# Feed-forward down projection: how the first addend of the first weight sums for steps 3 to 10 reaches its `act` place, and the Scalar, Pool and Vector handshake around it

A Trainium2 kernel in raw Bass, reviewed for correctness before it was run.

## The reference

~~~python
import math
import jax
import jax.numpy as jnp
from jax import lax
import numpy as np
D_MODEL = 1024
BATCH = 1
SEQ = 512
DEPTH = 4
N_MIXERS = 3
N_HEADS = 16
HEAD_DIM = 64
Q_DIM = N_HEADS * HEAD_DIM
N_KV_HEADS = 4
GQA_GROUP = N_HEADS // N_KV_HEADS
WINDOW = 128
BLOCK = 128
GMLP_WIDTH = D_MODEL
GMLP_CHUNK = 128
GMLP_GROUPS = 8
GMLP_GROUP_DIM = GMLP_WIDTH // GMLP_GROUPS
KV_RANK = 128
IDX_HEADS = 8
IDX_DIM = 64
TOPK_MAX = 256
REL_BUCKETS = 32
REL_MAX_DIST = 128
D_FF = 2816
CONV_WIDTH = 3
EPS = 1e-6
SWA_IN = (N_HEADS + 2 * N_KV_HEADS) * HEAD_DIM
DSA_SPLITS = (Q_DIM, Q_DIM + KV_RANK, Q_DIM + KV_RANK + IDX_HEADS * IDX_DIM, Q_DIM + KV_RANK + IDX_HEADS * IDX_DIM + IDX_DIM)
DSA_IN = DSA_SPLITS[3] + IDX_HEADS
kernel_name = 'hybrid_swa_gmlp_dsa_convffn'
def rms_norm(x, g):
    xf = x.astype(jnp.float32)
    y = xf * lax.rsqrt(jnp.mean(xf * xf, axis=-1, keepdims=True) + EPS)
    return (y * g.astype(jnp.float32)).astype(x.dtype)
def layer_norm(x, g, b):
    xf = x.astype(jnp.float32)
    mu = jnp.mean(xf, axis=-1, keepdims=True)
    var = jnp.mean(jnp.square(xf - mu), axis=-1, keepdims=True)
    y = (xf - mu) * lax.rsqrt(var + EPS) * g.astype(jnp.float32) + b.astype(jnp.float32)
    return y.astype(x.dtype)
def rel_bucket(dist):
    max_exact = REL_BUCKETS // 2
    d = jnp.maximum(dist, 0)
    df = jnp.maximum(d, 1).astype(jnp.float32)
    large = max_exact + (jnp.log(df / max_exact) / math.log(REL_MAX_DIST / max_exact) * (REL_BUCKETS - max_exact)).astype(jnp.int32)
    large = jnp.minimum(large, REL_BUCKETS - 1)
    return jnp.where(d < max_exact, d, large)
def to_blocks(t):
    b, s = t.shape[:2]
    return jnp.moveaxis(t.reshape((b, s // BLOCK, BLOCK) + t.shape[2:]), 1, 0)
def from_blocks(t):
    nb, b = t.shape[:2]
    return jnp.moveaxis(t, 0, 1).reshape((b, nb * BLOCK) + t.shape[3:])
def swa_sink_attention(x, w_in, sinks, w_out, rel_bias):
    b, s, _ = x.shape
    nb = s // BLOCK
    q, k, v = jnp.split(x @ w_in, [Q_DIM, Q_DIM + N_KV_HEADS * HEAD_DIM], axis=-1)
    q = q.reshape(b, s, N_KV_HEADS, GQA_GROUP, HEAD_DIM)
    def with_prev(t):
        t = t.reshape(b, nb, BLOCK, N_KV_HEADS, HEAD_DIM)
        prev = jnp.pad(t, ((0, 0), (1, 0), (0, 0), (0, 0), (0, 0)))[:, :-1]
        return jnp.moveaxis(jnp.concatenate([prev, t], axis=2), 1, 0)
    kw, vw = with_prev(k), with_prev(v)
    q_pos = jnp.arange(BLOCK)[:, None] + BLOCK
    k_pos = jnp.arange(2 * BLOCK)[None, :]
    dist = q_pos - k_pos
    band = (dist >= 0) & (dist < WINDOW)
    first = (jnp.arange(nb) == 0)[:, None, None]
    mask = band[None] & ~(first & (k_pos < BLOCK)[None])
    bias = rel_bias[rel_bucket(dist)].astype(jnp.float32)
    bias = bias.reshape(BLOCK, 2 * BLOCK, N_KV_HEADS, GQA_GROUP).transpose(2, 3, 0, 1)
    sink = sinks.astype(jnp.float32).reshape(N_KV_HEADS, GQA_GROUP)[..., None, None]
    scale = HEAD_DIM ** -0.5
    def block_attn(args):
        qb, kb, vb, mb = args
        sc = jnp.einsum('bqkgd,bskd->bkgqs', qb, kb).astype(jnp.float32) * scale + bias
        sc = jnp.where(mb, sc, -jnp.inf)
        m = jnp.maximum(jnp.max(sc, axis=-1, keepdims=True), sink)
        p = jnp.exp(sc - m)
        p = p / (jnp.sum(p, axis=-1, keepdims=True) + jnp.exp(sink - m))
        return jnp.einsum('bkgqs,bskd->bqkgd', p.astype(vb.dtype), vb)
    o = lax.map(block_attn, (to_blocks(q), kw, vw, mask))
    return from_blocks(o).reshape(b, s, Q_DIM) @ w_out
def chunked_gmlp(x, w_in, ln_g, ln_b, w_s, b_s, w_out):
    b, s, _ = x.shape
    nc = s // GMLP_CHUNK
    u, v = jnp.split(jax.nn.gelu(x @ w_in), 2, axis=-1)
    v = layer_norm(v, ln_g, ln_b).reshape(b, nc, GMLP_CHUNK, GMLP_GROUPS, GMLP_GROUP_DIM)
    causal = jnp.tril(jnp.ones((GMLP_CHUNK, GMLP_CHUNK), dtype=bool))
    ws = jnp.where(causal, w_s, jnp.zeros_like(w_s))
    mixed = jnp.einsum('gts,bnsgc->bntgc', ws, v) + b_s.T[:, :, None]
    return (u * mixed.reshape(b, s, GMLP_WIDTH)) @ w_out
def dsa_attention(x, w_in, kv_norm_g, kidx_norm_g, w_uk, w_uv, w_out, rel_bias):
    b, s, _ = x.shape
    top_k = min(TOPK_MAX, s // 4)
    q, c_kv, q_idx, k_idx, w_idx = jnp.split(x @ w_in, list(DSA_SPLITS), axis=-1)
    q = q.reshape(b, s, N_HEADS, HEAD_DIM)
    c_kv = rms_norm(c_kv, kv_norm_g)
    q_abs = jnp.einsum('bshd,rhd->bshr', q, w_uk)
    q_idx = q_idx.reshape(b, s, IDX_HEADS, IDX_DIM)
    k_idx = rms_norm(k_idx, kidx_norm_g)
    w_idx = w_idx * (IDX_HEADS ** -0.5 * IDX_DIM ** -0.5)
    key_pos = jnp.arange(s)
    scale = HEAD_DIM ** -0.5
    def block(args):
        n, qa, qi, wi = args
        q_pos = n * BLOCK + jnp.arange(BLOCK)
        sc = jax.nn.relu(jnp.einsum('bqhd,bsd->bqhs', qi, k_idx))
        sc = jnp.einsum('bqh,bqhs->bqs', wi, sc).astype(jnp.float32)
        sc = jnp.where(key_pos[None, :] <= q_pos[:, None], sc, -jnp.inf)
        _, idx = lax.top_k(sc, top_k)
        c_sel = jax.vmap(lambda c, i: c[i])(c_kv, idx)
        dist = q_pos[None, :, None] - idx
        bias = jnp.moveaxis(rel_bias[rel_bucket(dist)], -1, 1).astype(jnp.float32)
        logits = jnp.einsum('bqhr,bqkr->bhqk', qa, c_sel).astype(jnp.float32) * scale + bias
        logits = jnp.where((dist >= 0)[:, None], logits, -jnp.inf)
        p = jax.nn.softmax(logits, axis=-1).astype(c_sel.dtype)
        return jnp.einsum('bhqk,bqkr->bqhr', p, c_sel)
    nb = s // BLOCK
    o_lat = from_blocks(lax.map(block, (jnp.arange(nb), to_blocks(q_abs), to_blocks(q_idx), to_blocks(w_idx))))
    o = jnp.einsum('bshr,rhd->bshd', o_lat, w_uv).reshape(b, s, Q_DIM)
    return o @ w_out
def conv_ffn(x, w_up, conv_w, conv_b, w_down):
    h = x @ w_up
    ch = h.shape[-1]
    h = lax.conv_general_dilated(h, conv_w[:, None, :], window_strides=(1,), padding=((CONV_WIDTH - 1, 0),), dimension_numbers=('NWC', 'WIO', 'NWC'), feature_group_count=ch) + conv_b
    gate, val = jnp.split(h, 2, axis=-1)
    return (jax.nn.silu(gate) * val) @ w_down
def setup_inputs(seed: int = 0) -> dict:
    key = jax.random.key(seed)
    ks = list(jax.random.split(key, 128))
    def nrm(shape, scale):
        return jax.random.normal(ks.pop(), shape, jnp.float32) * scale
    def gain(n):
        return 1.0 + nrm((n,), 0.02)
    inp = {}
    inp['x'] = nrm((BATCH, SEQ, D_MODEL), 1.0)
    inp['rel_bias'] = nrm((REL_BUCKETS, N_HEADS), 0.5)
    for i in range(DEPTH):
        p = 'l%d_' % i
        inp[p + 'norm_pre_mix'] = gain(D_MODEL)
        inp[p + 'norm_post_mix'] = gain(D_MODEL)
        kind = i % N_MIXERS
        if kind == 0:
            inp[p + 'attn_w_in'] = nrm((D_MODEL, SWA_IN), D_MODEL ** -0.5)
            inp[p + 'attn_sinks'] = nrm((N_HEADS,), 0.5)
            inp[p + 'attn_w_out'] = nrm((Q_DIM, D_MODEL), Q_DIM ** -0.5)
        elif kind == 1:
            inp[p + 'gmlp_w_in'] = nrm((D_MODEL, 2 * GMLP_WIDTH), D_MODEL ** -0.5)
            inp[p + 'gmlp_ln_g'] = gain(GMLP_WIDTH)
            inp[p + 'gmlp_ln_b'] = nrm((GMLP_WIDTH,), 0.02)
            inp[p + 'gmlp_w_s'] = nrm((GMLP_GROUPS, GMLP_CHUNK, GMLP_CHUNK), GMLP_CHUNK ** -0.5)
            inp[p + 'gmlp_b_s'] = 1.0 + nrm((GMLP_GROUPS, GMLP_CHUNK), 0.02)
            inp[p + 'gmlp_w_out'] = nrm((GMLP_WIDTH, D_MODEL), GMLP_WIDTH ** -0.5)
        else:
            inp[p + 'dsa_w_in'] = nrm((D_MODEL, DSA_IN), D_MODEL ** -0.5)
            inp[p + 'dsa_kv_norm'] = gain(KV_RANK)
            inp[p + 'dsa_kidx_norm'] = gain(IDX_DIM)
            inp[p + 'dsa_w_uk'] = nrm((KV_RANK, N_HEADS, HEAD_DIM), KV_RANK ** -0.5)
            inp[p + 'dsa_w_uv'] = nrm((KV_RANK, N_HEADS, HEAD_DIM), KV_RANK ** -0.5)
            inp[p + 'dsa_w_out'] = nrm((Q_DIM, D_MODEL), Q_DIM ** -0.5)
        inp[p + 'norm_pre_ffn'] = gain(D_MODEL)
        inp[p + 'norm_post_ffn'] = gain(D_MODEL)
        inp[p + 'ffn_w_up'] = nrm((D_MODEL, 2 * D_FF), D_MODEL ** -0.5)
        inp[p + 'ffn_conv_w'] = nrm((CONV_WIDTH, 2 * D_FF), CONV_WIDTH ** -0.5)
        inp[p + 'ffn_conv_b'] = nrm((2 * D_FF,), 0.02)
        inp[p + 'ffn_w_down'] = nrm((D_FF, D_MODEL), D_FF ** -0.5)
    return inp
def reference(x, rel_bias,
              l0_norm_pre_mix, l0_norm_post_mix, l0_attn_w_in, l0_attn_sinks, l0_attn_w_out,
              l0_norm_pre_ffn, l0_norm_post_ffn, l0_ffn_w_up, l0_ffn_conv_w, l0_ffn_conv_b, l0_ffn_w_down,
              l1_norm_pre_mix, l1_norm_post_mix, l1_gmlp_w_in, l1_gmlp_ln_g, l1_gmlp_ln_b, l1_gmlp_w_s, l1_gmlp_b_s, l1_gmlp_w_out,
              l1_norm_pre_ffn, l1_norm_post_ffn, l1_ffn_w_up, l1_ffn_conv_w, l1_ffn_conv_b, l1_ffn_w_down,
              l2_norm_pre_mix, l2_norm_post_mix, l2_dsa_w_in, l2_dsa_kv_norm, l2_dsa_kidx_norm, l2_dsa_w_uk, l2_dsa_w_uv, l2_dsa_w_out,
              l2_norm_pre_ffn, l2_norm_post_ffn, l2_ffn_w_up, l2_ffn_conv_w, l2_ffn_conv_b, l2_ffn_w_down,
              l3_norm_pre_mix, l3_norm_post_mix, l3_attn_w_in, l3_attn_sinks, l3_attn_w_out,
              l3_norm_pre_ffn, l3_norm_post_ffn, l3_ffn_w_up, l3_ffn_conv_w, l3_ffn_conv_b, l3_ffn_w_down):
    mixers = [
        (l0_attn_w_in, l0_attn_sinks, l0_attn_w_out),
        (l1_gmlp_w_in, l1_gmlp_ln_g, l1_gmlp_ln_b, l1_gmlp_w_s, l1_gmlp_b_s, l1_gmlp_w_out),
        (l2_dsa_w_in, l2_dsa_kv_norm, l2_dsa_kidx_norm, l2_dsa_w_uk, l2_dsa_w_uv, l2_dsa_w_out),
        (l3_attn_w_in, l3_attn_sinks, l3_attn_w_out),
    ]
    norms = [
        (l0_norm_pre_mix, l0_norm_post_mix, l0_norm_pre_ffn, l0_norm_post_ffn),
        (l1_norm_pre_mix, l1_norm_post_mix, l1_norm_pre_ffn, l1_norm_post_ffn),
        (l2_norm_pre_mix, l2_norm_post_mix, l2_norm_pre_ffn, l2_norm_post_ffn),
        (l3_norm_pre_mix, l3_norm_post_mix, l3_norm_pre_ffn, l3_norm_post_ffn),
    ]
    ffns = [
        (l0_ffn_w_up, l0_ffn_conv_w, l0_ffn_conv_b, l0_ffn_w_down),
        (l1_ffn_w_up, l1_ffn_conv_w, l1_ffn_conv_b, l1_ffn_w_down),
        (l2_ffn_w_up, l2_ffn_conv_w, l2_ffn_conv_b, l2_ffn_w_down),
        (l3_ffn_w_up, l3_ffn_conv_w, l3_ffn_conv_b, l3_ffn_w_down),
    ]
    for i in range(DEPTH):
        pre_mix, post_mix, pre_ffn, post_ffn = norms[i]
        h = rms_norm(x, pre_mix)
        kind = i % N_MIXERS
        if kind == 0:
            m = swa_sink_attention(h, *mixers[i], rel_bias)
        elif kind == 1:
            m = chunked_gmlp(h, *mixers[i])
        else:
            m = dsa_attention(h, *mixers[i], rel_bias)
        x = x + rms_norm(m, post_mix)
        x = x + rms_norm(conv_ffn(rms_norm(x, pre_ffn), *ffns[i]), post_ffn)
    return x
_drawn_inputs = setup_inputs
def setup_inputs(seed=0):
    import zlib
    import numpy as np
    out = dict(_drawn_inputs(seed))
    spreads = {}
    factors = {'l0_attn_sinks': 2.736,
     'l1_gmlp_ln_g': 3.302,
     'l1_gmlp_ln_b': 3.334,
     'l1_gmlp_b_s': 2.727,
     'l1_norm_post_ffn': 2.734,
     'l2_norm_post_mix': 5.353,
     'l2_dsa_kv_norm': 5.234,
     'l2_norm_pre_ffn': 5.07,
     'l2_norm_post_ffn': 7.042,
     'l2_ffn_conv_b': 4.846,
     'l3_norm_pre_mix': 6.759,
     'l3_norm_post_mix': 31.069,
     'l3_attn_sinks': 50.724,
     'l3_norm_pre_ffn': 22.154,
     'l3_norm_post_ffn': 42.908,
     'l3_ffn_conv_b': 21.685}
    for name, (base, spread) in spreads.items():
        noise = np.random.default_rng([zlib.crc32(name.encode()), seed]).standard_normal(out[name].shape)
        drawn = base * np.exp(spread * noise) if base else spread * noise
        out[name] = jnp.asarray(drawn.astype(out[name].dtype))
    for name, factor in factors.items():
        out[name] = (out[name] * factor).astype(out[name].dtype)
    return out
~~~

## The kernel before

This version passed the check below.

Parts that the change does not touch are left out, as marked.

~~~python
import math
from contextlib import ExitStack
import numpy as np
import concourse.bass as bass
from concourse import mybir
P = 128
D = 1024
SEQ = 512
DEPTH = 4
KT = D // P
TT = SEQ // P
HEADS = 16
HD = 64
KV_HEADS = 4
PAIRS = HEADS // 2
FF = 2816
FFT = FF // P
GROUPS = 8
IDX_HEADS = 8
IDX_IN = P + HD + IDX_HEADS
TOPK = 128
BUCKETS = 32
MAX_DIST = 128
EPS = 1e-6
RING = 4
RAW = 4
AHEAD = RING
KINDS = [i % 3 for i in range(DEPTH)]
IN_SLABS = {0: 12, 1: 16, 2: 16}
OUT_SLABS = D // P
UP_SLABS = 2 * FFT
FAST, FAST_END = 4, 18
FASTS = (FAST_END - FAST) // 2
PARTS = "a11", "x1", "x2", "x3", "x4"
STEPS = FFT // 2
DOWN_SLOTS = FFT + 2 * STEPS
LAYER_SLABS = [IN_SLABS[k] + OUT_SLABS + UP_SLABS + DOWN_SLOTS for k in KINDS]
BASE = [sum(LAYER_SLABS[:i]) for i in range(DEPTH)]
DOWN = [b + n - DOWN_SLOTS for b, n in zip(BASE, LAYER_SLABS)]
SLABS = sum(LAYER_SLABS)
UNITS = PAIRS * TT
DOUBLES = UNITS // 2
ATT = {0: 0, 2: 1, 3: 2}
MASKED = -1.0e30
FUTURE = -1.0e38
TAKEN = -3.0e38
REV = 384
# ... lines 48 to 61 left out
def build(nc, slabs, x_in, gains, conv, sinks, rel_bias, onehot, wsT, ln_g, ln_b, b_s, kv_g, kidx_g, out):
    f32, f32r, bf16 = mybir.dt.float32, mybir.dt.float32r, mybir.dt.bfloat16
    ALU = mybir.AluOpType
    ACT = mybir.ActivationFunctionType
    AX = mybir.AxisListType
    bias_dram = [nc.dram_tensor(f"bias_dram{t}", [P, HEADS, 2 * P], f32, kind="Internal").ap() for t in range(2)]
    x_dram = nc.dram_tensor("x_dram", [TT, P, D], f32, kind="Internal").ap()
    bias_rows = nc.dram_tensor("bias_rows", [HEADS, 2 * REV], f32, kind="Internal").ap()
    with ExitStack() as ctx:
        def sb(name, shape, dt=f32):
            return ctx.enter_context(nc.sbuf_tensor(name, shape, dt))
        def sem(name):
            return ctx.enter_context(nc.semaphore(name))
        raw = sb("raw", [P, RAW, D])
        w_hi = sb("w_hi", [P, RING, D], f32r)
        w_lo = sb("w_lo", [P, RING, D], f32r)
# ... lines 78 to 123 left out
        ps = ctx.enter_context(nc.psum_tensor("ps", [P, 8, SEQ], f32))
        raw_in = [sem(f"raw_in{r}") for r in range(RAW)]
        hi_made = sem("hi_made")
        lo_made = sem("lo_made")
# ... lines 128 to 184 left out
        up_c = sem("up_c")
        t1_first = sem("t1_first")
        t1_in = sem("t1_in")
        op_hi = sem("op_hi")
        op_lo = sem("op_lo")
        t1_hi = sem("t1_hi")
        t1_lo = sem("t1_lo")
# ... lines 192 to 262 left out
        K_AT, Q_AT, QI_AT, SC_AT, KI_AT = 8, 16, 0, 4, 7
        WS = act[:, 8:10, :].rearrange("p a (g t) -> p (a g) t", t=P)
        LNG = act[:, 10:12, :]
        LNB = act[:, 12:14, :]
        BS = act[:, 14:16, :].rearrange("p a (g t) -> p (a g) t", t=P)
        U_AT = 16
        EXTRA = 3
        AFTER_POOL = {}
# ... lines 271 to 273 left out
        EARLY = 4
        HALVED = [2 * L for L in range(1, DEPTH) if KINDS[L] == 2]
        SQUARES = TT + 2 * TT * (2 * DEPTH - 1) + TT - 1 + len(HALVED)
        def half_squares(k):
            return TT + 2 * TT * (k - 1) + 4 + HALVED.index(k)
        EARLY_TILES = {}
# ... lines 280 to 298 left out
        def made(c):
            return loaded(c) - sum(up_slab(L, q, e) <= c for L in range(DEPTH) for q in range(FAST, FAST_END, 2) for e in range(2))
        def raw_slot(c):
            return (loaded(c) - 1) % RAW
        def raw_count(c):
            return 16 * ((loaded(c) - 1) // RAW + 1)
        def dram(c):
            L = max(i for i in range(DEPTH) if BASE[i] <= c)
# ... lines 307 to 329 left out
        HALF = SEQ // 2
# ... lines 331 to 334 left out
        def pa_place(j):
            return flat_vbuf[:, SEQ * j:SEQ * (j + 1)] if j < 8 else flat_bias[:, SEQ * (j - 8):SEQ * (j - 7)]
        def t1_place(j):
            return act[:, {0: 22, 1: 23, 2: 1}.get(j, 2 * j), :]
        EARLY_OPS = 3
        T1_DMA = 3
        def t_count(L, j, n):
            steps = STEPS * L + j
            return 3 * steps + T1_DMA * L + min(j, T1_DMA) + (n if j < T1_DMA else n - 1)
        def t1_count(L, j):
            return 16 * ((STEPS - T1_DMA) * L + j - T1_DMA + 1)
        def op_parts(j):
# ... lines 347 to 375 left out
        def part_source(L, q, name):
            row2, row1 = raw_slot(up_slab(L, q)), raw_slot(up_slab(L, q, 1))
            return {"a11": raw[:, row1, :], "x1": raw[:, row2, :], "x2": sum_place(),
                    "x3": raw[:, row1, 0:SEQ], "x4": raw[:, row1, SEQ:D]}[name]
        def part_places(L, q, name):
            if name in ("x2", "x3"):
# ... lines 382 to 399 left out
        IN_PLACES = (0, 0), (0, 1), (1, 1), (1, 0)
# ... lines 401 to 415 left out
        AT_OUT = 6
        AT_LAG, AT_VALUES_LAG = 3, 4
        AT_SET = 10 * P
        flat_act = act.rearrange("p a b -> p (a b)")
        AT_A_HI = {2 * c + 6: c for c in range(OUT_SLABS)}
        AT_A_LO = {2 * c + 7: c for c in range(OUT_SLABS)}
        AT_FILL = {DOUBLES: (0, (0, 1)), DOUBLES + 1: (0, (2, 3)), DOUBLES + 2: (1, (0, 1)), DOUBLES + 3: (1, (2, 3))}
        AT_LAST_QUERY = {0: range(0, 3), 1: range(3, 6), 2: range(6, KT)}
# ... lines 424 to 433 left out
        IDX_STEPS = (TT - 1) * IDX_HEADS // 2
        CHOOSING = slice(P, SEQ)
        IDX_FILL = {1: ((4, 2, 6),), 3: ((4, 6, 8), (5, 0, 2)), 5: ((5, 2, 4),), 8: ((5, 4, 8),)}
# ... lines 437 to 439 left out
        SW_Q, SW_OUT, SW_PT = 4, 6, 7
# ... lines 441 to 470 left out
        def _(sp):
# ... lines 472 to 476 left out
            for r in range(RAW):
                sp.dma_start(raw[:, r, :], slabs[r]).then_inc(raw_in[r], 16)
            load_x(2)
            load_x(3)
            for s in range(2):
                sp.dma_start(sink_sb[:, s, :], sinks[s].partition_broadcast(P)).then_inc(sinks_in, 16)
            def ring(c, i=0):
                sp.wait_ge(lo_made, 4 * i + (made(c) - RAW))
                sp.dma_start(raw[:, raw_slot(c), :], slabs[4 * i + dram(c)]).then_inc(raw_in[raw_slot(c)], 16)
            def ring_slabs(first, end):
                loops = (end - first) // RAW
# ... lines 488 to 500 left out
            for L, kind in enumerate(KINDS):
# ... lines 502 to 523 left out
                for q in range(FAST, FAST_END + 2, 2):
                    for e in range(2):
# ... lines 526 to 531 left out
                        else:
                            sp.wait_ge(part_lo_made["x1"], fast(L, q - 2) + 1)
                            sp.wait_ge(up_x2, fast(L, q - 2) + 1)
                            sp.wait_ge(up_x3, fast(L, q - 2) + 1)
                        sp.dma_start(raw[:, raw_slot(c), :], slabs[dram(c)]).then_inc(raw_in[raw_slot(c)], 16)
                    if q < FAST_END:
                        for e in range(2):
                            c = up_slab(L, q + 1, e)
                            sp.wait_ge(lo_made, made(c - RAW))
                            sp.dma_start(raw[:, raw_slot(c), :], slabs[dram(c)]).then_inc(raw_in[raw_slot(c)], 16)
                ring_slabs(up_slab(L, FAST_END + 1), DOWN[L] + FFT)
                for j in range(STEPS):
# ... lines 544 to 550 left out
        def _(pool):
# ... lines 552 to 565 left out
                                   pattern=[[0, HEADS], [-1, P]], channel_multiplier=1).then_inc(bias_ready, 1)
            def swa_probs(L):
                s, a = ATT[L] // 2, ATT[L]
                D0 = DOUBLES * s
                def sink_columns(d):
                    m = d // 2
                    pool.tensor_copy(sw_pair(d)[:, :, :, P], nsink[:, s, 2 * m:2 * m + 2].unsqueeze(1).to_broadcast([P, 2, 2]))\
                        .then_inc(sw_sink, 1)
                def part(d):
                    first = 1 if d % 2 == 0 else 0
                    own, previous = (places[:, first:2, :, :].rearrange("p b e c -> p (b e) c")
                                     for places in (sw_own(d), sw_previous(d)))
                    pool.wait_ge(sw_pT_ev, D0 + d + 1)
                    if d >= 3:
                        pool.wait_ge(sw_values, D0 + d - 2)
                    pool.affine_select(out=previous, in_=own, compare_op=ALU.is_gt, fill=0.0, base=0,
                                       pattern=[[0, 2 * (2 - first)], [-1, P]], channel_multiplier=1).then_inc(sw_parted, 1)
                    pool.affine_select(out=own, in_=own, compare_op=ALU.is_ge, fill=0.0, base=0,
                                       pattern=[[0, 2 * (2 - first)], [1, P]], channel_multiplier=-1).then_inc(sw_parted, 1)
                pool.wait_ge(nsink_made, 1)
                pool.wait_ge(q_ev, PAIRS * a + 1)
                def normalise(d):
                    b = tiles_of(d)[0]
                    pool.wait_ge(sw_recip, D0 + d + 1)
                    probs = sw_pair(d)[:, :, :, 0:P]
                    pool.tensor_tensor(probs, probs, rden[:, b:b + 2, :].unsqueeze(3).to_broadcast([P, 2, 2, P]), ALU.mult)\
                        .then_inc(sw_norm, 1)
                    if d + 4 < DOUBLES:
                        sink_columns(d + 4)
                for d in range(4):
                    sink_columns(d)
                for m in range(PAIRS + 1):
                    if m >= 1:
                        part(2 * m - 2)
                        part(2 * m - 1)
                    if m < PAIRS:
                        normalise(2 * m)
                        normalise(2 * m + 1)
            def at_probs(n):
                for d in range(DOUBLES):
                    pool.wait_ge(at_recip, d + 1)
                    for i, b in enumerate(at_tiles(d)):
                        j, probs = 2 * (d % 2) + i, at_scored(d, i)
                        pool.tensor_tensor(probs, probs, rden[:, j, :].unsqueeze(2).to_broadcast([P, 2, (b + 1) * P]),
                                           ALU.mult).then_inc(at_norm, 1)
                    if d in (5, 7):
                        split_lo(n + 16 + d // 2, n + 17 + d // 2)
            def split_lo(n, end):
                pool.wait_ge(lo_made, made(n) - 1)
                for c in range(n, end):
                    pool.wait_ge(hi_made, made(c))
                    pool.tensor_tensor(w_lo[:, c % RING, :], raw[:, raw_slot(c), :], w_hi[:, c % RING, :].bitcast(f32),
                                       ALU.subtract).then_inc(lo_made, 1)
            def down_sums(L, j):
                a21, a11, a22, a12 = quarters(j)
                s1, kept, s4 = s1_place(j), pa_place(j)[:, 0:HALF], pa_place(j)[:, HALF:SEQ]
                done = 5 * ((STEPS - 1) * L + j)
                pool.wait_ge(gated, FFT * L + 2 * j + 2)
                if j == 0:
                    pool.wait_ge(in_lo, 4 * (L + 1))
                pool.tensor_tensor(s1, a21, a22, ALU.add).then_inc(s_made, 1)
                pool.tensor_copy(kept, a12).then_inc(s_made, 1)
                pool.tensor_tensor(a21, a11, a21, ALU.subtract).then_inc(s_made, 1)
                pool.wait_ge(s_made, done + 2)
                pool.tensor_tensor(a12, s1, a11, ALU.subtract).then_inc(s_made, 1)
                pool.wait_ge(s_made, done + 4)
                pool.tensor_tensor(s4, kept, a12, ALU.subtract).then_inc(s_made, 1)
            def first_sums(L):
                for j in range(T1_DMA, STEPS):
                    even = slabs[dram(DOWN[L] + 2 * j)]
                    pool.wait_ge(op_lo, STEPS * L + j + 1)
                    pool.dma_start(t1_place(j), even[:, 0:SEQ]).then_inc(t1_first, 16)
                    pool.wait_ge(t1_first, t1_count(L, j))
                    pool.dma_start(t1_place(j), even[:, SEQ:D], accum_op=ALU.add).then_inc(t1_in, 16)
            for L, kind in enumerate(KINDS):
                if kind == 1:
                    pool.wait_ge(layer_in, 64)
                    pool.affine_select(out=WS, in_=WS, compare_op=ALU.is_ge, fill=0.0, base=0,
                                       pattern=[[0, GROUPS], [1, P]], channel_multiplier=-1).then_inc(ws_masked, 1)
                elif kind == 0:
                    mask_bias(ATT[L])
                if kind == 2:
                    for b in range(1, TT):
                        pool.wait_ge(isc_sum, 2 * (IDX_STEPS - TT + 1 + b))
                        last = act[:, SC_AT + b - 1, toks(b)]
                        pool.affine_select(out=last, in_=last, compare_op=ALU.is_ge, fill=FUTURE, base=0,
                                           pattern=[[-1, P]], channel_multiplier=1).then_inc(isc_causal, 1)
                    split_lo(BASE[L] + 8, BASE[L] + 14)
                    mask_bias(ATT[L])
                    split_lo(BASE[L] + 14, BASE[L] + 18)
                if kind == 0:
                    swa_probs(L)
                elif kind == 2:
                    at_probs(BASE[L])
                for j in range(STEPS - 1):
                    down_sums(L, j)
                first_sums(L)
        @block.scalar
        def _(sc):
            squares = [0]
            def split_hi(c, i=0):
                if isinstance(i, int):
                    c, i = c + 4 * i, 0
                    if c >= SLABS:
                        return
                sc.wait_ge(raw_in[raw_slot(c)], 64 // RAW * i + raw_count(c))
                if made(c) > RING:
                    sc.wait_ge(w_used, 4 * i + (c - (RING + EARLY if early(c - RING) else RING) + 1))
                if isinstance(i, int) and summed(c):
                    L = max(k for k in range(DEPTH) if DOWN[k] <= c)
                    j, odd = divmod(c - DOWN[L], 2)
                    sc.wait_ge(t_made, t_count(L, j, 3 + odd))
                sc.activation(w_hi[:, c % RING, :], raw[:, raw_slot(c), :], ACT.Copy).then_inc(hi_made, 1)
            def split_early(c):
                n = max(b for b in EARLY_TILES if b <= c)
                sc.wait_ge(early_in[c - n], 16 * passed(n))
                sc.activation(weight(0, c), early_raw(c), ACT.Copy).then_inc(early_hi, 1)
            def root_table():
                sc.activation(rt[:, 15:16], eps[:, 0:1], ACT.Sqrt)
            def exp_table():
                sc.activation(rt[:, 15:16], eps[:, 0:1], ACT.Exp)
            def load_gains(k, post=True, pre=True):
                if k > 0 and post:
                    sc.wait_ge(xn_made, TT * k)
                    sc.dma_start(g_post[:, :], gains[2 * k - 1].partition_broadcast(P)).then_inc(gains_in, 16)
                if k < 2 * DEPTH and pre:
                    sc.dma_start(g_pre[:, :], gains[2 * k].partition_broadcast(P)).then_inc(gains_in, 16)
            def load_bias(L):
                sc.wait_ge(early_lo, EARLY * passed(BASE[L]))
                sc.wait_ge(rows_out, 48)
                sc.dma_start(bias[:, :, :], bias_dram[1 if KINDS[L] == 2 else 0]).then_inc(bias_in, 16)
            def spread_rows(table):
                sc.wait_ge(rows_out, 16)
                rows = bass.AP(bias_rows.tensor, REV * table + P - 1, [[2 * REV, HEADS], [-1, P], [1, 2 * P]])
                sc.dma_start(bias_dram[table].rearrange("q h s -> h q s"), rows).then_inc(rows_out, 16)
            def norm_steps(k, n):
                post = k > 0
                def root(places, source, column, done):
                    if squares[0]:
                        sc.wait_ge(squared, squares[0])
                    sc.activation(places, source, ACT.Square, accum_out=ss[:, column:column + 1]).then_inc(squared, 1)
                    squares[0] += 1
                    sc.wait_ge(squared, squares[0])
# ... lines 709 to 724 left out
                def hi(t):
                    sc.wait_ge(xn_T, TT * k + t + 1)
                    sc.activation(h_hi[:, :, toks(t)], ps[:, 2 * t:2 * t + 2, :].rearrange(
                        "p a (k t) -> p (a k) t", t=P), ACT.Copy).then_inc(h_hi_made, 1)
                def root_halves(t):
                    for half in range(2):
# ... lines 731 to 763 left out
            def norms(k, n):
# ... lines 765 to 771 left out
                for stage, number in order:
                    stage(number)
                    if k == 0 and stage is split_hi and number == n:
                        sc.wait_ge(rows_mm, 1)
                        sc.activation(flat_act[0:HEADS, D:D + 2 * REV].rearrange("p (t c) -> p t c", t=2),
                                      ps[0:HEADS, 6:8, 0:REV], ACT.Copy).then_inc(rows_sb, 1)
                    if k == 0 and stage is hi and number == 0:
                        sc.wait_ge(rows_sb, 1)
# ... lines 780 to 782 left out
            def down(n0, tiles, ready, r0, parts=0, first=False):
                def a_part(c, i=0):
# ... lines 785 to 787 left out
                    sc.wait_ge(consts_in, 16 * EXTRA)
                    sc.activation(input_places(c, tiles)[0], act[:, 4 * i + c, :], ACT.Copy).then_inc(a_hi_made, 1)
                if first:
                    a_part(0)
# ... lines 792 to 812 left out
            def attention(L):
                n, a = BASE[L], ATT[L]
                nw = n + IN_SLABS[2]
                def evac_pT(d):
# ... lines 817 to 820 left out
                    if d >= 3:
                        sc.wait_ge(at_values, d - 2)
                    sc.activation(at_probs_T(d, 0), ps[:, 4:6, 0:w], ACT.Copy).then_inc(at_pT_ev[0], 1)
                def exps(d):
                    for i in range(2):
# ... lines 826 to 831 left out
                def a_part(c):
                    sc.wait_ge(at_o_ev, 2 * c + 2)
                    if c == 2:
                        sc.wait_ge(w_used, nw)
                    sc.activation(sw_outputs(c)[0], act[:, Q_AT + c, :], ACT.Copy).then_inc(a_hi_made, 1)
                for d in range(DOUBLES + AT_VALUES_LAG + 1):
                    if AT_LAG < d < DOUBLES + AT_LAG:
# ... lines 839 to 843 left out
                    if d == 1:
                        sc.wait_ge(w_used, nw)
                        sc.activation(act[:, Q_AT + PAIRS - 1, :], ps[:, 7, :], ACT.Copy, scale=HD ** -0.5).then_inc(q_ev, 1)
                        split_hi(n + 15 + AHEAD)
                    if d == DOUBLES - 1:
# ... lines 849 to 855 left out
            def swa_mix(L):
                n, s = BASE[L], ATT[L] // 2
                D0, nq, nw = DOUBLES * s, n + 4, n + 12
                def evac_q(m):
                    sc.wait_ge(w_used, nq + m + 1)
                    sc.activation(act[:, Q_AT + m, :], ps[:, sw_query_bank(m), :], ACT.Copy, scale=HD ** -0.5).then_inc(q_ev, 1)
                def evac_pT(d):
                    sc.wait_ge(sw_pT, D0 + d + 1)
                    if d >= 3:
                        sc.wait_ge(sw_values, D0 + d - 2)
                    sc.activation(sw_own(d), ps[:, SW_PT, :].rearrange("p (b e c) -> p b e c", b=2, e=2), ACT.Copy)\
                      .then_inc(sw_pT_ev, 1)
                def exps(d):
# ... lines 869 to 876 left out
                def a_part(c):
                    sc.wait_ge(sw_o_ev, PAIRS * s + c + 1)
                    if c == 2:
                        sc.wait_ge(w_used, nw)
                    sc.activation(sw_outputs(c)[0], act[:, c, :], ACT.Copy).then_inc(a_hi_made, 1)
                def evac_last(m):
                    sc.wait_ge(sw_values, D0 + 2 * m + 2)
                    sc.activation(act[:, m, :], ps[:, sw_last_bank(m), :], ACT.Copy).then_inc(sw_last_ev, 1)
                for c in range(4):
                    split_hi(n + c + AHEAD)
# ... lines 887 to 941 left out
            def dsa_in(L):
# ... lines 943 to 955 left out
                def evac_qi(m):
                    sc.wait_ge(w_used, n + 2 + m + 1)
                    sc.activation(act[:, QI_AT + m, CHOOSING], ps[:, 2 + m, CHOOSING], ACT.Copy).then_inc(qi_ev, 1)
                def relu(i):
                    w = (idx_step(i)[1] + 1) * P
# ... lines 961 to 967 left out
                for i in range(IDX_STEPS):
                    if i == 2:
                        sc.wait_ge(ix_T, 2)
                        sc.activation(a_hi[:, 0, :], ps[:, 6, :], ACT.Copy).then_inc(c_hi_made, 1)
                    if i == 4:
                        evac_qi(2)
# ... lines 974 to 978 left out
                def evac_q(m, used):
                    sc.wait_ge(w_used, used)
                    sc.activation(act[:, Q_AT + m, :], ps[:, 4 + m % 4, :], ACT.Copy, scale=HD ** -0.5).then_inc(q_ev, 1)
                    split_hi(used - 1 + AHEAD)
                evac_q(0, n + 7)
                for o in range(16):
# ... lines 985 to 988 left out
                    dst = act[:, K_AT + o, :] if o < 8 else vbuf[:, (o - 8) // 2, (o % 2) * SEQ:(o % 2 + 1) * SEQ]
                    sc.activation(dst, ps[:, o % 4, :], ACT.Copy).then_inc(kvp_ev, 1)
                    if o % 8 == 7:
                        split_hi(n + 7 + o // 8 + AHEAD)
                for m in range(1, PAIRS - 1):
                    evac_q(m, n + 9 + m)
            def ffn_up(L, n0):
# ... lines 996 to 1013 left out
                def copy(q, n):
# ... lines 1015 to 1018 left out
                    if q > FAST:
                        sc.wait_ge(up_c, 3 * fast(L, q - 2) + (1, 3, 2)[n])
                    sc.activation(kept_sum(n), ps[:, up_bank(q, 0), 0:HALF], ACT.Copy).then_inc(up_copy, 1)
                def part_hi(q, name):
                    even, odd = up_slab(L, q), up_slab(L, q, 1)
                    if name == "a11":
                        sc.wait_ge(raw_in[raw_slot(odd)], raw_count(odd))
                        if q > FAST:
                            sc.wait_ge(up_mm, 5 * fast(L, q - 2) + 2)
# ... lines 1028 to 1044 left out
                    else:
                        sc.wait_ge(up_x4, fast(L, q) + 1)
                        sc.wait_ge(w_used, even + 1)
                    sc.activation(part_places(L, q, name)[0], part_source(L, q, name), ACT.Copy)                      .then_inc(part_hi_made[name], 1)
                def in_high(n):
                    sc.wait_ge(in_sum, 8 * L + 5 + n)
                    sc.wait_ge(x_out, 16 * TT * (L + 1))
                    hi, _ = in_parts(n)
                    sc.activation(hi, whole(*IN_PLACES[n]), ACT.Copy).then_inc(in_hi, 1)
                def period(q):
                    i = q // 2
# ... lines 1056 to 1109 left out
                for q in range(FAST, FAST_END, 2):
                    period(q)
                tap(1, end - 2, 1)
                split_hi(up_slab(L, FAST_END + 1))
                silu(1, end - 2)
                split_hi(up_slab(L, FAST_END + 1, 1))
                operand(L, 1)
                s1(L, 4)
                s1(L, 5)
                pair(0, end - 1)
                operand(L, 2)
                s1(L, 6)
                s1(L, 7)
                pair(1, end - 1)
                tap(0, end, 0)
                split_hi(DOWN[L])
                tap(0, end, 1)
                split_hi(DOWN[L] + 1)
                silu(0, end)
                tap(1, end, 0)
                split_hi(DOWN[L] + 2)
                tap(1, end, 1)
                split_hi(DOWN[L] + 3)
                operand(L, 3)
                silu(1, end)
            def operand(L, j):
                if j < STEPS - 1:
                    sc.wait_ge(s_made, 5 * ((STEPS - 1) * L + j + 1))
                else:
                    sc.wait_ge(s_last, 4 * L + 3)
                if 0 < j < EARLY_OPS:
                    sc.wait_ge(xn_made, TT * (2 * L + 2))
                elif j:
                    sc.wait_ge(w_used, DOWN[L] + (2 * j - 6 if j - 4 >= EARLY_OPS else 0))
                sc.activation(op_parts(j)[0], act[:, 2 * j:2 * j + 2, :], ACT.Copy).then_inc(op_hi, 1)
            def s1(L, j):
                if j < S1_AHEAD:
                    sc.wait_ge(s_made, 5 * ((STEPS - 1) * L + j + 1))
                else:
                    sc.wait_ge(w_used, DOWN[L] + 16 + (j - S1_AHEAD) // 2 * 2)
                sc.activation(s1_parts(j)[0], s1_place(j), ACT.Copy).then_inc(s1_hi, 1)
            def ffn_down(L, k):
                n0, n = DOWN[L], DOWN[L] + DOWN_SLOTS
                root_post, root_pre, hi, store, last_tile, root_halves = norm_steps(k, n)
                pre = k < 2 * DEPTH
                def t1(j):
                    slot = t1_slot(L, j)
                    if j < T1_DMA:
                        sc.wait_ge(t_made, t_count(L, j, 1))
                    else:
                        sc.wait_ge(t1_in, t1_count(L, j))
                    sc.wait_ge(w_used, slot - RING + 1)
                    sc.activation(w_hi[:, slot % RING, 0:SEQ], t1_place(j), ACT.Copy).then_inc(t1_hi, 1)
                    if j >= S1_AHEAD:
                        s1(L, j)
                def pa(j):
                    sc.wait_ge(w_used, second_slot(L, j - PA_RING) + 1 if j >= PA_RING else n0 + FFT)
                    if j == STEPS - 1:
                        sc.wait_ge(s_last, 4 * L + 4)
                    hi, _ = pa_parts(j)
                    sc.activation(hi, pa_place(j).rearrange("p (a b) -> p a b", a=2), ACT.Copy).then_inc(pa_hi, 1)
                def second(j):
                    split_hi(second_slot(L, j))
                sc.wait_ge(gated, FFT * (L + 1))
                sc.activation(pa_place(STEPS - 1)[:, 0:HALF], quarters(STEPS - 1)[3], ACT.Copy).then_inc(kept_last, 1)
                split_hi(n0 + 4)
                split_hi(n0 + 5)
                for j in range(3, STEPS):
                    if j + 1 < STEPS:
                        operand(L, j + 1)
                    split_hi(n0 + 2 * j)
                    split_hi(n0 + 2 * j + 1)
                t1(0)
                t1(1)
                for i in range(2):
                    sc.wait_ge(p1_done, 2 * L + i + 1)
                    sc.activation(p1_place(i), ps[:, 4 + 2 * i, :], ACT.Copy).then_inc(p1_kept, 1)
                load_gains(k)
                t1(2)
                t1(3)
                for j in range(PA_RING):
                    t1(4 + j)
                    pa(j)
                t1(STEPS - 1)
                for j in range(4):
                    second(j)
                root_table()
                root_post(0)
                second(4)
                if not pre:
                    root_post(1)
                    store(0)
                    second(5)
                    store(1)
                    for j in range(6, STEPS):
                        second(j)
                        pa(j)
                    root_post(2)
                    store(2)
                    last_tile()
                    return
                root_pre(0)
                second(5)
                root_post(1)
                second(6)
                pa(6)
                root_pre(1)
                second(7)
                pa(7)
                sc.wait_ge(t1_lo, STEPS * (L + 1))
                sc.wait_ge(s1_lo, STEPS * (L + 1))
                split_early(n)
                second(8)
                pa(8)
                hi(0)
                second(9)
                pa(9)
                second(10)
                pa(10)
                hi(1)
                split_early(n + 1)
                split_early(n + 2)
                if KINDS[L + 1] == 2:
                    root_halves(2)
                    split_early(n + 3)
                    root_pre(2)
                    root_post(3)
                    hi(2)
                    root_pre(3)
                else:
                    root_post(2)
                    root_post(3)
                    root_pre(2)
                    split_early(n + 3)
                    root_pre(3)
                    hi(2)
                hi(3)
            sc.dma_start(rb_sb[:, :], rel_bias).then_inc(rows_in, 16)
            sc.dma_start(flat_act[0:BUCKETS, 0:2 * REV], onehot).then_inc(rows_in, 16)
            sc.wait_ge(consts_made, 7)
            sc.activation(rt[:, 15:16], eps[:, 0:1], ACT.Sqrt)
# ... lines 1251 to 1282 left out
        def _(ve):
            def split_lo(c, i=0):
# ... lines 1285 to 1290 left out
                ve.wait_ge(hi_made, 4 * i + made(c))
                ve.tensor_tensor(w_lo[:, c % RING, :], raw[:, raw_slot(c), :], w_hi[:, c % RING, :].bitcast(f32),
                                 ALU.subtract).then_inc(lo_made, 1)
            def split_early(c):
# ... lines 1295 to 1666 left out
            def ffn_up(L, n0):
# ... lines 1668 to 1703 left out
                def x1(q):
                    even = up_slab(L, q)
                    row2 = raw_slot(even)
                    ve.wait_ge(raw_in[row2], raw_count(even))
                    ve.tensor_tensor(raw[:, row2, 0:SEQ], raw[:, row2, 0:SEQ], raw[:, row2, SEQ:D], ALU.add).then_inc(up_x1, 1)
                def x3_x4(q):
                    row2, row1 = raw_slot(up_slab(L, q)), raw_slot(up_slab(L, q, 1))
                    ve.wait_ge(up_x2, fast(L, q) + 1)
                    ve.wait_ge(part_lo_made["a11"], fast(L, q) + 1)
                    ve.tensor_tensor(raw[:, row1, 0:SEQ], sum_place(), raw[:, row2, SEQ:D], ALU.subtract).then_inc(up_x3, 1)
                    ve.tensor_tensor(raw[:, row1, SEQ:D], raw[:, row1, SEQ:D], sum_place(), ALU.add).then_inc(up_x4, 1)
                def x2(q):
                    row2, row1 = raw_slot(up_slab(L, q)), raw_slot(up_slab(L, q, 1))
                    ve.wait_ge(up_x1, fast(L, q) + 1)
                    ve.wait_ge(raw_in[row1], raw_count(up_slab(L, q, 1)))
                    if q > FAST:
                        ve.wait_ge(part_lo_made["x2"], fast(L, q))
                    ve.tensor_tensor(sum_place(), raw[:, row2, 0:SEQ], raw[:, row1, 0:SEQ], ALU.add).then_inc(up_x2, 1)
                def differ(n):
                    b11, b12, b22, b21 = (whole(*place) for place in IN_PLACES)
# ... lines 1724 to 1843 left out
            def operand(L, j):
                hi, lo = op_parts(j)
                ve.wait_ge(op_hi, STEPS * L + j + 1)
                ve.tensor_tensor(lo, act[:, 2 * j:2 * j + 2, :], hi.bitcast(f32), ALU.subtract).then_inc(op_lo, 1)
            def first_sum(L, j):
                even = DOWN[L] + 2 * j
                b11, b12 = raw[:, raw_slot(even), 0:SEQ], raw[:, raw_slot(even), SEQ:D]
                ve.wait_ge(raw_in[raw_slot(even)], raw_count(even))
                if j == 2:
                    ve.wait_ge(op_lo, STEPS * L + 1)
                ve.tensor_tensor(t1_place(j), b12, b11, ALU.add).then_inc(t_made, 1)
            def odd_sum(L, j):
                even, odd = DOWN[L] + 2 * j, DOWN[L] + 2 * j + 1
                b12, b22 = raw[:, raw_slot(even), SEQ:D], raw[:, raw_slot(odd), SEQ:D]
                ve.wait_ge(raw_in[raw_slot(odd)], raw_count(odd))
                ve.tensor_tensor(b22, b22, b12, ALU.subtract).then_inc(t_made, 1)
            def next_sum(L, j):
                even, odd = DOWN[L] + 2 * j, DOWN[L] + 2 * j + 1
                b11, b12 = raw[:, raw_slot(even), 0:SEQ], raw[:, raw_slot(even), SEQ:D]
                t3 = raw[:, raw_slot(odd), SEQ:D]
                ve.wait_ge(t_made, t_count(L, j, 2))
                ve.tensor_tensor(b12, t3, b11, ALU.subtract).then_inc(t_made, 1)
            def last_sum(L, j):
                even, odd = DOWN[L] + 2 * j, DOWN[L] + 2 * j + 1
                b21, t2 = raw[:, raw_slot(odd), 0:SEQ], raw[:, raw_slot(even), SEQ:D]
                ve.wait_ge(t_made, t_count(L, j, 3))
                ve.tensor_tensor(b21, b21, t2, ALU.add).then_inc(t_made, 1)
            def ffn_down(L, k):
                n0, n = DOWN[L], DOWN[L] + DOWN_SLOTS
                def t1(j):
                    slot = t1_slot(L, j)
                    ve.wait_ge(t1_hi, STEPS * L + j + 1)
                    ve.tensor_tensor(w_lo[:, slot % RING, 0:SEQ], t1_place(j), w_hi[:, slot % RING, 0:SEQ].bitcast(f32),
                                     ALU.subtract).then_inc(t1_lo, 1)
                    if j >= S1_AHEAD:
# ... lines 1879 to 2014 left out
        def _(pe):
# ... lines 2016 to 2464 left out
            def ffn_up(L, n0):
# ... lines 2466 to 2481 left out
                for q in range(FAST, FAST_END, 2):
                    even, f = up_slab(L, q), fast(L, q)
                    if q >= FAST + 4:
                        pe.wait_ge(tap0, UP_SLABS * L + 2 * (q - 4) + 2)
# ... lines 2486 to 2497 left out
                    pe.wait_ge(tap0, UP_SLABS * L + 2 * q)
                    forward(even + 2, 0, 2)
                    pe.wait_ge(up_c, 3 * f + 2)
                    product(q, 0, 0, "a22", in_parts(3), False, True).then_inc(up_mm, 1)
                    pe.wait_ge(part_lo_made["x4"], f + 1)
                    product(q, 1, 1, "x4", h_quarter(1, 1), False, True).then_inc(up_mm, 1)
                    forward(even + 3, 0, 3)
                for q in range(FAST_END, FFT):
                    pe.wait_ge(tap0, UP_SLABS * L + 2 * q - 2)
                    forward(up_slab(L, q), 0, 2 * (q % 2))
                    forward(up_slab(L, q, 1), 0, 2 * (q % 2) + 1)
            def ffn_down(L, k):
# ... lines 2510 to 2533 left out
                def arrived(j):
                    pe.wait_ge(op_lo, STEPS * L + j + 1)
                    pe.wait_ge(lo_made, made(n0 + 2 * j))
                def odd_arrived(j):
# ... lines 2538 to 2667 left out
BIAS_READY = [1, 2, 3]
# ... lines 2669 to 2711 left out
def kernel(**inputs):
# ... lines 2713 to 2716 left out
    args = [nc.dram_tensor(n, a.shape, mybir.dt.from_np(a.dtype), kind="ExternalInput").ap() for n, a in arrays.items()]
    out = nc.dram_tensor("out", (1, SEQ, D), mybir.dt.float32, kind="ExternalOutput").ap()
# ... lines 2719 to 2722 left out
~~~

## The change

For steps 3 to 10 of the down projection, the sum of the two halves of the even slab is built in a freed `act` row by a plain DMA followed by an accumulating DMA. The first half is already on chip in `raw` when the Scalar engine splits that slab. The change therefore has the Scalar engine copy it into place and signal `t1_first` once per step. Pool then waits on that count and issues only the accumulating DMA, which saves a DMA and a DMA round trip per step.

~~~diff
--- before.py
+++ after.py
@@ -632,11 +632,9 @@
                 pool.tensor_tensor(s4, kept, a12, ALU.subtract).then_inc(s_made, 1)
             def first_sums(L):
                 for j in range(T1_DMA, STEPS):
                     even = slabs[dram(DOWN[L] + 2 * j)]
-                    pool.wait_ge(op_lo, STEPS * L + j + 1)
-                    pool.dma_start(t1_place(j), even[:, 0:SEQ]).then_inc(t1_first, 16)
-                    pool.wait_ge(t1_first, t1_count(L, j))
+                    pool.wait_ge(t1_first, t1_count(L, j) // 16)
                     pool.dma_start(t1_place(j), even[:, SEQ:D], accum_op=ALU.add).then_inc(t1_in, 16)
             for L, kind in enumerate(KINDS):
                 if kind == 1:
                     pool.wait_ge(layer_in, 64)
@@ -1176,8 +1174,12 @@
                 split_hi(n0 + 5)
                 for j in range(3, STEPS):
                     if j + 1 < STEPS:
                         operand(L, j + 1)
+                    even = n0 + 2 * j
+                    sc.wait_ge(op_lo, STEPS * L + j + 1)
+                    sc.wait_ge(raw_in[raw_slot(even)], raw_count(even))
+                    sc.activation(t1_place(j), raw[:, raw_slot(even), 0:SEQ], ACT.Copy).then_inc(t1_first, 1)
                     split_hi(n0 + 2 * j)
                     split_hi(n0 + 2 * j + 1)
                 t1(0)
                 t1(1)
~~~

## The check

The check is the build for the chip, then a run in the instruction-level simulator with its race detector on. The run must end, and the outputs must be finite and agree with the reference within bounds. The ways it can end:

A. it passes
B. a data race: two accesses to the same memory (SBUF, PSUM or DRAM) that nothing orders, a PSUM bank conflict among them
C. a semaphore race: a wait that different increments can meet, or an increment or clear that is not ordered with a wait and can change what the wait sees
D. deadlock or hang: instructions wait on each other for ever, whether the build finds the cycle, the simulator stops, or the run times out
E. NaN or inf turns up in an output or on the way
F. wrong values: finite, but they differ from the reference by more than the check allows
G. a read of memory that was never written or still holds another tile's data, or an access out of bounds
H. the build refuses the kernel: no space, an operand or instruction that the hardware rules do not allow, or a check of the builder such as low-precision accumulation
I. the chip stops the program with an error

## The review, before the run

**Counts on `t1_first`.** `STEPS` is 11 and `T1_DMA` is 3, so each layer has eight copies, each adding 1. Pool waits for `t1_count(L, j) // 16 = 8*L + j - 2`. In layer 0 that is 1 to 8, and in layer 3 it is 25 to 32. The Scalar loop `for j in range(3, STEPS)` makes the same eight increments in the same order. The old DMA increments are gone, so units are not mixed. Only `first_sums` is seen to wait on this semaphore.

**Source data.** The copy reads `raw[:, raw_slot(even), 0:SEQ]` after waiting for `raw_count(even)`. SP fills that slot from `slabs[dram(c)]`, the same slab the removed DMA read. Vector changes the halves in place:
- `odd_sum` writes the odd slab's second half.
- `next_sum` writes the even slab's second half (`b12`).
- `last_sum` writes the odd slab's first half.

None of them writes the even slab's first half, so it is still b11. The other addend comes from DRAM, so the overwritten b12 does not matter.

**Reloading `raw`.** SP refills the slot after `lo_made` for that slab. That needs `hi_made` from `split_hi(n0 + 2 * j)`, which follows the copy on the in-order Scalar engine. The read is finished before the refill.

**Destination.** `t1_place(j)` is `act` row 2j, rows 6 to 20.
- Scalar waits `op_lo >= STEPS*L + j + 1`, so Vector has finished reading the rows for the low part.
- The high part was read earlier on Scalar, and the same `op_lo` wait covers that read, since Vector waits for `op_hi` before its low part.
- Pool's `down_sums(j)` is complete, because `operand(L, j)` waited for all five `s_made` increments.
- Scalar can now write before Pool has issued `down_sums(8)` or `(9)`, but those use their own rows.
- For j = 10 the last sums sit behind `s_last` and the same `op_lo` wait that the DMA used.

The accumulating DMA follows the copy through `t1_first`. The reader `t1(j)` still waits on `t1_in`.

**Deadlock.** The new wait makes Scalar wait for Vector's low part of operand j before `split_hi(n0 + 2*j)`. Scalar issued that operand's high part one trip earlier, and operand 3 in `ffn_up`. It would hang if Vector placed that low part behind `split_lo(n0 + 2*j)`. That loop is not shown. PE's `arrived(j)` needs both `op_lo` and `lo_made` for the even slab, which fits the operand coming first. The `raw_in` wait repeats one in `split_hi`. Pool blocks nothing that Scalar needs before `t1(3)`.

**Least trusted place: `t1_in`.** The removed `t1_first` DMA was queued behind the previous accumulating DMA, and Pool waited for it. Now accumulating DMAs j and j+1 can be in flight together on one semaphore, while `t1(j)` waits for an intermediate multiple of 16. The Trainium skill's DMA page warns that two in-flight DMAs sharing a semaphore can fill each other's count, because each engine posts its own +1. A checker that orders one Pool queue first-in first-out accepts this. One that counts per DMA engine would call it a semaphore race. The old code had no direct wait between successive accumulating DMAs either and relied on the queue order in between. That favours acceptance but does not prove it.

**Numerics and build.** `act` and `raw` are fp32, and a Copy from fp32 to fp32 keeps the value. The sum b11 + b12 is formed by the same accumulating DMA as before. Shapes are [128, 512] on both sides, and Copy between SBUF tensors is already used throughout. No row is read before it is written.

Chances: A 0.76, B 0.06, C 0.08, D 0.06, E 0.005, F 0.02, G 0.005, H 0.01, I 0.0.

Forecast: A

## The result

The version failed with a semaphore race.

~~~text
SemaphoreRace: Activation (I-2764) waits for semaphore $179 t1_in >= 16, which can be met by Pool (I-1235) (incremented it to 16) and also by Pool (I-1249) (incremented it to 128): on hardware the wait may pass after either.
~~~

## The repair

A later version passed the same check. Against the failing version:

~~~diff
--- before.py
+++ after.py
@@ -628,18 +628,20 @@
                 pool.tensor_tensor(a21, a11, a21, ALU.subtract).then_inc(s_made, 1)
                 pool.wait_ge(s_made, done + 2)
                 pool.tensor_tensor(a12, s1, a11, ALU.subtract).then_inc(s_made, 1)
                 pool.wait_ge(s_made, done + 4)
                 pool.tensor_tensor(s4, kept, a12, ALU.subtract).then_inc(s_made, 1)
             def first_sums(L):
                 for j in range(T1_DMA, STEPS):
                     even = slabs[dram(DOWN[L] + 2 * j)]
                     pool.wait_ge(t1_first, t1_count(L, j) // 16)
+                    if L or j > T1_DMA:
+                        pool.wait_ge(t1_in, t1_count(L, j) - 16)
                     pool.dma_start(t1_place(j), even[:, SEQ:D], accum_op=ALU.add).then_inc(t1_in, 16)
             for L, kind in enumerate(KINDS):
                 if kind == 1:
                     pool.wait_ge(layer_in, 64)
                     pool.affine_select(out=WS, in_=WS, compare_op=ALU.is_ge, fill=0.0, base=0,
                                        pattern=[[0, GROUPS], [1, P]], channel_multiplier=-1).then_inc(ws_masked, 1)
                 elif kind == 0:
                     mask_bias(ATT[L])
                 if kind == 2:
~~~

## Why

**Cause.** Two of the three lines removed from `first_sums` matter here: `pool.dma_start(t1_place(j), even[:, 0:SEQ]).then_inc(t1_first, 16)` and `pool.wait_ge(t1_first, t1_count(L, j))`. Besides bringing in the first addend, they kept successive accumulating DMAs apart. The plain DMA of step j+1 was queued on Pool behind the accumulating DMA of step j. Pool waited for its full completion before issuing accumulating DMA j+1.

The new wait is `pool.wait_ge(t1_first, t1_count(L, j) // 16)`. It is met by Scalar's copy and says nothing about the previous accumulating DMA. All of those DMAs count on one semaphore, `t1_in`.

**How many can be in flight.** In `ffn_down`, Scalar makes all eight copies in `for j in range(3, STEPS)`. Only later does it reach `t1(3)` and its `sc.wait_ge(t1_in, t1_count(L, j))`. None of the copies waits on `t1_in`. In layer 0, `t1_first` can therefore reach 8, and Pool can issue all eight accumulating DMAs, before any of them has completed.

**The message in numbers.**
- `t1_count(0, 3)` is 16, so the waiter is `t1(3)` of layer 0.
- The increment to 16 belongs to j = 3, and the increment to 128 is the eighth, j = 10.
- The gap from I-1235 to I-1249 is 14 instructions, which fits seven trips of one wait and one DMA.
- 128 is also the last value that can compete. The increment to 144 belongs to layer 1 and needs a Scalar copy that follows layer 0's `t1(10)`, which waits for 128.

A DMA adds its 16 piecemeal, so a total of 16 may be made up from several of the eight. The "may pass after either" of the message names two of them: the increment of j = 3 or that of j = 10 can meet the wait.

**Repair.** `pool.wait_ge(t1_in, t1_count(L, j) - 16)`, placed before each accumulating DMA but the first, holds Pool until the previous one has added its full 16. For j = 4 in layer 0 the wait is for 16, and for j = 10 it is for 112. At most one accumulating DMA is then in flight on `t1_in`, so each multiple of 16 means that exactly the DMAs up to that step have finished. This cures the order and does not merely quiet the check.

The guard `if L or j > T1_DMA` only skips the first DMA of all, where the wait would be for 0. For j = 3 of later layers, the printed order already implies the wait through the previous layer's `t1(10)`, so it adds nothing there. The Scalar copy, its `op_lo` and `raw_in` waits, and the `// 16` stay unchanged in the version that passed, so they are not at fault.

**Not settled.** The tool stopped at this one wait. The waits of `t1(4)` to `t1(9)` have the same shape and are presumably ambiguous too, but no run shows that. How the checker derived the order in the earlier passing version is inferred from the removed lines.

## On a chip

Yes, it could do harm: the Trainium skill's page "DMA: Bandwidth & Descriptors" says each of the 16 engines posts its own +1 and that two DMAs in flight on one semaphore can fill each other's count, with stale partitions observed on trn2. Here `t1(3)` could pass while some partitions of its `act` row still hold only the first addend, giving wrong weight sums with no error. This rests on that page and the code; no chip run is shown.

## The review in hindsight

The review named the cause and chose another letter. It called `t1_in` the least trusted place, cited the rule about shared semaphores, and still gave C 0.08 and forecast A.

The step that went wrong was "The old code had no direct wait between successive accumulating DMAs either and relied on the queue order in between. That favours acceptance but does not prove it." The old code had more than queue order. It had `pool.wait_ge(t1_first, t1_count(L, j))`, a wait for the full completion of a DMA queued behind the previous accumulating DMA. By the skill's DMA page, each engine's semaphore write lands only after that engine's earlier writes, so the full count did order the two. The change deleted exactly that wait, and the earlier pass therefore said nothing about this order in the new code. The review had itself written, at the start of the same paragraph, that Pool waited for that DMA.

It also spoke of "accumulating DMAs j and j+1". Walking Scalar's loop to the end before `t1(3)` shows that all eight can be in flight, with nothing on `t1_in` between them.

It left open whether the checker would take one queue's first-in first-out order as enough. The message shows that queue order alone did not satisfy this checker.

## What to carry to other kernels

When a DMA and its wait are replaced by an engine copy, list everything that wait ordered, including earlier DMAs on the same queue that have no wait of their own. Then, for each semaphore that DMAs raise, count how many can be in flight before each intermediate wait. If more than one can, a multiple of 16 below their total does not name the DMA that finished. Wait for the previous count before issuing the next DMA, or give each in-flight buffer its own semaphore.
